# A change to a kernel

A Trainium2 kernel in raw Bass. Each change is traced through the code before it is run; then its result is given, and at the end why.

## The inputs

From the reference program:

~~~python
D_MODEL = 1024
BATCH = 1
SEQ = 1024
DEPTH = 1
GRID_W = 64
EPS = 1e-6
SSD_HEADS = 16
SSD_HEADDIM = 64
D_SSD = SSD_HEADS * SSD_HEADDIM
SSD_GROUPS = 4
SSD_HPG = SSD_HEADS // SSD_GROUPS
SSD_STATE = 128
SSD_CHUNK = 128
CONV_W = 5
D_XBC = D_SSD + 2 * SSD_GROUPS * SSD_STATE
NA_HEADS = 16
NA_HEADDIM = 64
D_NA = NA_HEADS * NA_HEADDIM
NA_KH = 8
NA_KW = 16
NA_QB = 16
NA_KB = NA_QB + NA_KW
PEER_HEADS = 8
PEER_NKEYS = 128
PEER_EXPERTS = PEER_NKEYS * PEER_NKEYS
PEER_TOPK = 16
PEER_DKEY = 256
PEER_DHALF = PEER_DKEY // 2
PEER_CHUNK = 128
IN_SIZES = (D_SSD, D_XBC, SSD_HEADS, SSD_HEADS, 3 * D_NA, D_MODEL, D_MODEL)
D_IN = sum(IN_SIZES)
IN_OFFSETS = [int(o) for o in np.cumsum(IN_SIZES)[:-1]]
kernel_name = "hybrid_ssd_natten_peer_block"
_drawn_inputs = setup_inputs
def setup_inputs(seed: int = 0) -> dict:
    key = jax.random.key(seed)
    ks = jax.random.split(key, 32)
    f32 = jnp.float32
    nrm = lambda k, shape, s: jax.random.normal(k, shape, f32) * s
    dt0 = jnp.exp(jax.random.uniform(ks[8], (DEPTH, 2, SSD_HEADS), f32) * (np.log(0.1) - np.log(0.001)) + np.log(0.001))
    dt_bias = dt0 + jnp.log(-jnp.expm1(-dt0))
    a_log = jnp.log(jax.random.uniform(ks[9], (DEPTH, 2, SSD_HEADS), f32, 1.0, 16.0))
    return {
        "x": nrm(ks[0], (BATCH, SEQ, D_MODEL), 1.0),
        "c": nrm(ks[1], (BATCH, D_MODEL), 1.0),
        "w_ada": nrm(ks[2], (DEPTH, D_MODEL, 6 * D_MODEL), D_MODEL ** -0.5),
        "b_ada": nrm(ks[3], (DEPTH, 6 * D_MODEL), 0.01),
        "norm1_g": 1.0 + nrm(ks[4], (DEPTH, D_MODEL), 0.05),
        "w_in": nrm(ks[5], (DEPTH, D_MODEL, D_IN), D_MODEL ** -0.5),
        "conv_w": nrm(ks[6], (DEPTH, CONV_W, D_XBC), CONV_W ** -0.5),
        "conv_b": nrm(ks[7], (DEPTH, D_XBC), 0.01),
        "dt_bias_f": dt_bias[:, 0],
        "dt_bias_b": dt_bias[:, 1],
        "a_log_f": a_log[:, 0],
        "a_log_b": a_log[:, 1],
        "d_skip": 1.0 + nrm(ks[10], (DEPTH, SSD_HEADS), 0.1),
        "ssd_norm_g": 1.0 + nrm(ks[11], (DEPTH, D_SSD), 0.05),
        "w_ssd_br": nrm(ks[12], (DEPTH, D_SSD, D_MODEL), D_SSD ** -0.5),
        "na_rpb": nrm(ks[13], (DEPTH, NA_HEADS, 2 * NA_KH - 1, 2 * NA_KW - 1), 0.1),
        "w_na_br": nrm(ks[14], (DEPTH, D_NA, D_MODEL), D_NA ** -0.5),
        "w_out": nrm(ks[15], (DEPTH, D_MODEL, D_MODEL), D_MODEL ** -0.5),
        "norm2_g": 1.0 + nrm(ks[16], (DEPTH, D_MODEL), 0.05),
        "peer_wq": nrm(ks[17], (DEPTH, D_MODEL, PEER_HEADS * PEER_DKEY), D_MODEL ** -0.5),
        "peer_keys": nrm(ks[18], (DEPTH, 2, PEER_NKEYS, PEER_DHALF), PEER_DHALF ** -0.5),
        "peer_u": nrm(ks[19], (DEPTH, PEER_EXPERTS, D_MODEL), D_MODEL ** -0.5),
        "peer_v": nrm(ks[20], (DEPTH, PEER_EXPERTS, D_MODEL), PEER_HEADS ** -0.5),
        "final_g": 1.0 + nrm(ks[21], (D_MODEL,), 0.05),
    }
def setup_inputs(seed=0):
    import zlib
    import numpy as np
    out = dict(_drawn_inputs(seed))
    spreads = {}
    factors = {'b_ada': 3.12, 'conv_b': 6.682, 'd_skip': 4.704, 'ssd_norm_g': 2.842, 'na_rpb': 4.343}
    for name, (base, spread) in spreads.items():
        noise = np.random.default_rng([zlib.crc32(name.encode()), seed]).standard_normal(out[name].shape)
        drawn = base * np.exp(spread * noise) if base else spread * noise
        out[name] = __import__('jax').numpy.asarray(drawn.astype(out[name].dtype))
    for name, factor in factors.items():
        out[name] = (out[name] * factor).astype(out[name].dtype)
    return out
~~~

## The kernel

This version passes the check below. Parts that the changes do not touch are left out, as marked.

~~~python
import numpy as np
import concourse.bass as bass
from concourse import mybir
from contextlib import ExitStack
P = 128
SEQ, DM = 1024, 1024
TT = SEQ // P
KD = DM // P
HALF = 512
GRID_W, GRID_H = 64, SEQ // 64
EPS = 1e-6
SSD_HEADS, HEADDIM, GROUPS, HPG, STATE = 16, 64, 4, 4, 128
CONV_W = 5
D_XBC = DM + 2 * GROUPS * STATE
XBC_BLOCKS = D_XBC // P
NA_HEADS, NA_KH, NA_KW = 16, 8, 16
PAIRS = NA_HEADS // 2
COL_Z, COL_XBC = 0, DM
COL_DT = COL_XBC + D_XBC
COL_QKV = COL_DT + 2 * SSD_HEADS
COL_GATES = COL_QKV + 3 * DM
MODS = 6 * DM
BIAS_ROWS, BIAS_COLS = 17, 128
BIAS_PAD = 48
PAD_ROWS = (BIAS_ROWS + 1) // 2
SLOTS = 16
MASKED = -1.0e30
PEER_HEADS, NKEYS, TOPK, DHALF = 8, 128, 16, 128
QW = PEER_HEADS * 2 * DHALF
PICKS = PEER_HEADS * TOPK
LOWEST = -3.0e38
def build_program(nc, a, out):
    f32, f32r = mybir.dt.float32, mybir.dt.float32r
    def scratch(name, shape):
        return nc.dram_tensor(name, shape, f32).ap()
    mod_scr = scratch("mod_scr", [MODS])
# ... lines 37 to 42 left out
    with top:
        def opener(ctx):
            def sb(name, shape, dt=f32):
                return ctx.enter_context(nc.sbuf_tensor(name, shape, dt))
            return sb
        def banks(ctx, name, n):
            return ctx.enter_context(nc.psum_tensor(name, [P, n * HALF], f32))
        stored = nc.alloc_semaphore(name="out_stored")
        held = []
        def sem(name):
            held.append(nc.alloc_semaphore(name=name))
            return held[-1]
        def retire_semaphores():
            nc.clear_and_free_semaphores(held)
            nc.all_engine_barrier()
            held.clear()
# ... lines 59 to 61 left out
        with mid:
# ... lines 63 to 68 left out
            X = sbm("X", [P, TT, DM])
            y_rstd = sbm("y_rstd", [P, TT])
            scan = ExitStack()
            with scan:
                sbs = opener(scan)
                BT = sbs("BT", [P, GROUPS, SEQ])
                CT = sbs("CT", [P, GROUPS, SEQ])
# ... lines 76 to 91 left out
def stage_condition(nc, a, opener, banks, sem, consts, xs, whole, n1, cT, mod_scr):
    ALU, ACT = mybir.AluOpType, mybir.ActivationFunctionType
    ident, upto, since, after, before, ones = consts
    ROWS = 3 * KD
    ctx = ExitStack()
    with ctx:
# ... lines 98 to 119 left out
        def ev_count(k, by_act):
            return sum((i % 3 == 1) == by_act for i in range(k + 1))
        with nc.Block() as block:
            @block.sync
            def _(sp):
                w_ada = a["w_ada"][0].rearrange("(k p) n -> p k n", p=P)
                x_v = a["x"][0].rearrange("(t p) d -> p t d", p=P)
                sp.dma_start(c_rows[:, :], a["c"].rearrange("a (k p) -> (a k) p", p=P)).then_inc(s_small, 16)
                sp.dma_start(rows[0:KD, :], a["norm1_g"][0].rearrange("(k p) -> k p", p=P)).then_inc(s_small, 16)
                sp.dma_start(rows[KD:, :], a["b_ada"][0, 0:2 * DM].rearrange("(r p) -> r p", p=P)).then_inc(s_small, 16)
                for i in range(2):
                    sp.dma_start(xs[:, 4 * i:4 * i + 4, :], x_v[:, 4 * i:4 * i + 4, :]).then_inc(s_x[i], 16)
                for k in range(KD):
                    sp.dma_start(ada[:, k, :], w_ada[:, k, 0:2 * DM]).then_inc(s_ada[k], 16)
            @block.gpsimd
            def _(pool):
                nc.gpsimd.memset(ident[:, :], 0.0).then_inc(const_zero, 1)
                for m in (upto, since, after, before):
                    nc.gpsimd.memset(m[:, :], 1.0).then_inc(const_zero, 1)
                nc.gpsimd.memset(ones[:, :], 1.0).then_inc(const_zero, 1)
                pool.wait_ge(const_zero, 6)
                nc.gpsimd.affine_select(out=ident[:, :], in_=ident[:, :], compare_op=ALU.not_equal, fill=1.0,
                                        base=0, pattern=[[-1, P]], channel_multiplier=1).then_inc(const_done, 1)
                for m, sign, op in ((upto, -1, ALU.is_ge), (since, 1, ALU.is_ge), (after, 1, ALU.is_gt), (before, -1, ALU.is_gt)):
                    nc.gpsimd.affine_select(out=m[:, :], in_=m[:, :], compare_op=op, fill=0.0, base=0,
                                            pattern=[[-sign, P]], channel_multiplier=sign).then_inc(const_done, 1)
# ... lines 146 to 206 left out
            def _(pe):
# ... lines 208 to 213 left out
                for k in range(KD):
# ... lines 215 to 219 left out
                    if k >= 3:
                        o = k - 3
                        pe.wait_ge(ev_act if o % 3 == 1 else ev_dve, ev_count(o, o % 3 == 1))
                    for t in range(TT):
                        last = nc.tensor.transpose(ps_n[k % 3][:, t * P:(t + 1) * P], xs[:, t, k * P:(k + 1) * P], ident[:, :])
                    last.then_inc(tr_done, 1)
def stage_project(nc, a, opener, banks, sem, w_in, ident, ones, n1, cT, X, BT, CT, dt, dA, mod_scr, rpb_scr):
    f32r = mybir.dt.float32r
    ALU, ACT = mybir.AluOpType, mybir.ActivationFunctionType
    NH2 = 2 * SSD_HEADS
    RW, RS = 2, 2
    DT_BLOCK = 0
    ctx = ExitStack()
    with ctx:
# ... lines 234 to 249 left out
        AC = 4 * DM // XBC_BLOCKS
        MB = 4 * DM // P
# ... lines 252 to 268 left out
        with nc.Block() as block:
            @block.sync
            def _(sp):
                def load_x(b):
                    sp.dma_start(w_x[:, b % RW, :, :], w_in[:, :, COL_XBC + b * P:COL_XBC + (b + 1) * P]).then_inc(s_wx[b % RW], 16)
                def load_ada(b):
                    c0 = 2 * DM + b * AC
                    sp.dma_start(ada[:, b % 2, :, :], w_ada[:, :, c0:c0 + AC]).then_inc(s_ada[b % 2], 16)
# ... lines 277 to 279 left out
                sp.dma_start(taps_rows[CONV_W * XBC_BLOCKS:, :], a["conv_b"][0].rearrange("(b p) -> b p", p=P)).then_inc(s_small, 16)
                sp.dma_start(dt_bias[:, 0:SSD_HEADS], a["dt_bias_f"][0].partition_broadcast(P)).then_inc(s_small, 16)
                sp.dma_start(dt_bias[:, SSD_HEADS:], a["dt_bias_b"][0].partition_broadcast(P)).then_inc(s_small, 16)
                sp.dma_start(a_exp[:, 0:SSD_HEADS], a["a_log_f"][0].partition_broadcast(P)).then_inc(s_small, 16)
                sp.dma_start(a_exp[:, SSD_HEADS:], a["a_log_b"][0].partition_broadcast(P)).then_inc(s_small, 16)
                sp.dma_start(w_dt[:, :, :], w_in[:, :, COL_DT:COL_DT + NH2]).then_inc(s_small, 16)
                load_ada(0)
# ... lines 287 to 294 left out
                sp.wait_ge(rows_done, 1)
                sp.dma_start(mod_scr[2 * DM:].rearrange("(r p) -> r p", p=P), mod_rows[:, :]).then_inc(s_modw, 16)
                sp.wait_ge(s_modw, 32)
            @block.gpsimd
# ... lines 299 to 322 left out
                def split_hi(b):
                    act.wait_ge(s_wx[b % RW], 16 * (b // RW + 1))
                    if b >= RS:
                        act.wait_ge(x_mm, b - RS + 1)
                    nc.scalar.activation(w_parts[0][:, b % RS, :, :], w_x[:, b % RW, :, :], ACT.Copy).then_inc(hi_done, 1)
# ... lines 328 to 367 left out
                def split_lo(b):
                    v.wait_ge(s_wx[b % RW], 16 * (b // RW + 1))
                    v.wait_ge(hi_done, b + 2)
                    if b >= RS:
                        v.wait_ge(x_mm, b - RS + 1)
                    nc.vector.tensor_tensor(w_parts[1][:, b % RS, :, :], w_x[:, b % RW, :, :], w_parts[0][:, b % RS, :, :],
                                            ALU.subtract).then_inc(lo_done, 1)
# ... lines 375 to 467 left out
def exact_products(nc, bank, stationary, moving, ks):
    for k in ks:
        for n, (left, right) in enumerate(((0, 0), (0, 1), (1, 0))):
            last = nc.tensor.matmul(bank, stationary(left, k), moving(right, k), start=(k == 0 and n == 0), stop=(k == KD - 1 and n == 2))
    return last
def stage_gates(nc, opener, banks, sem, w_in, n1, zg_scr):
    f32r = mybir.dt.float32r
    ALU, ACT = mybir.AluOpType, mybir.ActivationFunctionType
    cols = [COL_Z, COL_Z + HALF] + [COL_GATES + i * HALF for i in range(4)]
    CB, KH = len(cols), KD // 2
    RP, RS = KD + KH, 4
    ctx = ExitStack()
    with ctx:
        sb = opener(ctx)
        w = sb("w_z", [P, 2, KH, HALF])
        parts = [sb(f"w_z_{part}", [P, RP, HALF], f32r) for part in ("hi", "lo")]
# ... lines 484 to 488 left out
        def wait_used(engine, q):
            n, k = divmod(q, KD)
            if q >= 0:
                if k < KD - 1:
                    engine.wait_ge(used, n * (KD - 1) + k + 1)
                else:
                    engine.wait_ge(mm_done, (n + 1) * TT)
        with nc.Block() as block:
            @block.sync
            def _(sp):
                def load(u):
                    n, half = divmod(u, 2)
                    sp.dma_start(w[:, half, :, :], w_in[:, half * KH:(half + 1) * KH, cols[n]:cols[n] + HALF]).then_inc(s_w[half], 16)
# ... lines 502 to 515 left out
            def _(act):
                def split_hi(n, k):
                    q = n * KD + k
                    act.wait_ge(s_w[k // KH], 16 * (n + 1))
                    wait_used(act, q - RP)
                    nc.scalar.activation(parts[0][:, q % RP, :], w[:, k // KH, k % KH, :], ACT.Copy).then_inc(hi_done, 1)
                for k in range(KD):
                    split_hi(0, k)
                for m in range(CB * TT):
                    n, t = divmod(m, TT)
                    act.wait_ge(mm_done, m + 1)
                    if m >= RS:
                        act.wait_ge(s_st[m % RS], 16 * (m // RS))
                    nc.scalar.activation(staged[:, m % RS, :], ps[m % 4][:, :], ACT.Silu if n < 2 else ACT.Sigmoid).then_inc(act_done, 1)
                    if n + 1 < CB and t in (3, 4):
                        for k in range((t - 3) * KH // 2, (t - 2) * KH // 2):
# ... lines 532 to 536 left out
            def _(v):
                for q in range(CB * KD):
                    n, k = divmod(q, KD)
                    v.wait_ge(s_w[k // KH], 16 * (n + 1))
                    v.wait_ge(hi_done, q + 1)
                    wait_used(v, q - RP)
                    nc.vector.tensor_tensor(parts[1][:, q % RP, :], w[:, k // KH, k % KH, :], parts[0][:, q % RP, :],
                                            ALU.subtract).then_inc(lo_done, 1)
# ... lines 545 to 559 left out
def stage_attention(nc, a, opener, banks, sem, w_in, ident, n1, rpb_scr, na_scr):
    f32 = mybir.dt.float32
    ALU, ACT, AX = mybir.AluOpType, mybir.ActivationFunctionType, mybir.AxisListType
    UPP = 2 * TT
    UNITS = PAIRS * UPP
    f32r = mybir.dt.float32r
    SPAN = NA_KH * GRID_W + GRID_W
# ... lines 567 to 570 left out
    GROUP = (("v", 0), ("v", 1), ("t", 0), ("q", 0), ("t", 1), ("q", 1), ("k", 0), ("k", 1))
    items = [(g, i) for g, (kind, _) in enumerate(GROUP) for i in range(4 if kind == "t" else 8)]
    cost = [0.25 if GROUP[g][0] == "t" else 1.0 for g, _ in items]
    parts = [[] for _ in range(UPP)]
# ... lines 575 to 577 left out
    KINDS = "vqk"
    SPLIT_AFTER = (1, 5, 7)
# ... lines 580 to 582 left out
    with ctx:
# ... lines 584 to 589 left out
        V = sb("V", [P, 2, TT, P])
        bias = sb("bias", [P, 2, SLOTS, GRID_W])
        colmask = sb("colmask", [P, GRID_W])
        S = sb("S", [P, 2, SPAN])
        PT = sb("PT", [P, 2, 5, P])
# ... lines 595 to 597 left out
        O = sb("O", [P, 2, TT, HEADDIM])
# ... lines 599 to 611 left out
        def groups_before(p):
            return p * len(GROUP)
        def wait_for_split(engine, c):
            engine.wait_ge(s_w[c % 2], 16 * (c // 2 + 1))
            if c >= 2:
                engine.wait_ge(proj_mm, groups_before((c - 2) // 3) + SPLIT_AFTER[(c - 2) % 3] + 1)
        with nc.Block() as block:
            @block.sync
            def _(sp):
                def load_w(c):
                    p, kind = divmod(c, 3)
                    if p < PAIRS:
                        if c >= 2:
                            sp.wait_ge(lo_done, c - 1)
                        c0 = COL_QKV + "qkv".index(KINDS[kind]) * DM + p * P
                        sp.dma_start(w[:, c % 2, :, :], w_in[:, :, c0:c0 + P]).then_inc(s_w[c % 2], 16)
                def load_bias(h):
                    for r in range(2):
                        src = rpb_scr[h, 1 - r:1 - r + SLOTS, :, :].rearrange("s q k -> q s k")
                        sp.dma_start(bias[r * GRID_W:(r + 1) * GRID_W, h % 2, :, :], src).then_inc(s_bias[h % 2], 16)
# ... lines 632 to 671 left out
                def proj_evac(p, g):
                    kind, half = GROUP[g]
                    n = groups_before(p) + g
                    act.wait_ge(proj_mm, n + 1)
                    if kind == "t":
                        dst, src = V[:, p % 2, 4 * half:4 * half + 4, :], ps_j[n % 2][:, :].rearrange("p (t n) -> p t n", t=4)
                    else:
                        whole = dict(q=qT[:, p % 2, :], k=kT[:, p % 2, :], v=vT[:, :])[kind]
                        dst, src = whole[:, half * HALF:(half + 1) * HALF], ps_j[n % 2][:, :]
                    nc.scalar.activation(dst, src, ACT.Copy).then_inc(proj_ev, 1)
                def probs_evac(u):
                    j = u % TT
                    act.wait_ge(pt_mm, u + 1)
                    if u >= 2:
                        act.wait_ge(pv_done, u - 1)
                    nc.scalar.activation(PT[:, u % 2, 0:4, :], ps_p[:, 0:HALF].rearrange("p (b n) -> p b n", b=4), ACT.Copy).then_inc(pt_ev, 1)
                    if inner[j]:
                        nc.scalar.activation(PT[0:GRID_W, u % 2, 4, :], ps_p[0:GRID_W, HALF:HALF + P], ACT.Copy).then_inc(pt_ev2, 1)
                def split_hi(c):
                    if c < 3 * PAIRS:
                        wait_for_split(act, c)
                        nc.scalar.activation(w_parts[0][:, c % 2, :, :], w[:, c % 2, :, :], ACT.Copy).then_inc(hi_done, 1)
# ... lines 694 to 717 left out
                def scale_out(u):
                    p, s = divmod(u, UPP)
                    hh, j = divmod(s, TT)
                    v.wait_ge(exp_done, u + 1)
                    nc.vector.reciprocal(rinv[:, u % 2:u % 2 + 1], rsum[:, u % 2:u % 2 + 1]).then_inc(rinv_done, 1)
                    v.wait_ge(pv_done, u + 1)
                    v.wait_ge(rinv_done, u + 1)
                    if j == 0 and p >= 1:
                        v.wait_ge(s_out[hh], 16 * p)
                    nc.vector.tensor_scalar(O[:, hh, j, :], ps_o,
                                            rinv[:, u % 2:u % 2 + 1], None, ALU.mult).then_inc(o_done, 1)
                def split_lo(c):
                    if c < 3 * PAIRS:
                        wait_for_split(v, c)
                        v.wait_ge(hi_done, c + 1)
                        nc.vector.tensor_tensor(w_parts[1][:, c % 2, :, :], w[:, c % 2, :, :], w_parts[0][:, c % 2, :, :],
                                                ALU.subtract).then_inc(lo_done, 1)
# ... lines 735 to 763 left out
            def _(pe):
                def project(p, part):
                    for g, i in part:
                        kind, half = GROUP[g]
# ... lines 768 to 789 left out
                for u in range(UNITS + 1):
# ... lines 791 to 805 left out
                    if u >= 1:
# ... lines 807 to 809 left out
                        if t >= 1:
                            pe.wait_ge(pt_ev, t)
                            pe.wait_ge(pt_ev2, inner_before(t)) if inner_before(t) else None
                        if inner[j] and t >= 1:
                            pe.wait_ge(o_done, t)
# ... lines 815 to 839 left out
def stage_ssd(nc, a, opener, banks, sem, consts, X, BT, CT, dt, dA, zg_scr, y_rstd):
    f32 = mybir.dt.float32
    ALU, ACT, AX = mybir.AluOpType, mybir.ActivationFunctionType, mybir.AxisListType
    ident, upto, since, after, before, ones = consts
    H, GP = SSD_HEADS, HPG * HEADDIM
    UNITS = TT * GROUPS
    TAB = TT * H
    ctx = ExitStack()
    with ctx:
# ... lines 849 to 860 left out
        E = sb("E", [P, 2, HPG, P])
        cb = sb("cb", [P, 2, P])
        M = sb("M", [P, 2, 2, HPG, P])
        off = sb("off", [P, 2, GP])
        skip = sb("skip", [P, GP])
        Y = sb("Y", [P, DM])
# ... lines 867 to 883 left out
        def by_head(t, n=H, w=HEADDIM):
            return t.unsqueeze(2).broadcast_to([P, n, w])
        def heads(t):
            return t.rearrange("p (h e) -> p h e", e=HEADDIM)
        with nc.Block() as block:
            @block.sync
            def _(sp):
                sp.dma_start(d_skip[:, :], a["d_skip"][0].partition_broadcast(P)).then_inc(s_skip, 16)
                for c in range(TT):
                    if c >= 2:
                        sp.wait_ge(gated, c - 1)
                    sp.dma_start(z[:, c % 2, :], zg_scr[0, c * P:(c + 1) * P, :]).then_inc(s_z[c % 2], 16)
# ... lines 896 to 899 left out
                def build_rhs(u):
                    c, g = divmod(u, GROUPS)
                    if u >= 2:
                        pool.wait_ge(a_mm, u - 1)
                    for d, mask in ((0, upto), (1, since)):
                        nc.gpsimd.tensor_tensor(rhs[:, u % 2, d, :, :], mask[:, :].unsqueeze(1).broadcast_to([P, HPG, P]),
                                                dA[:, c, d * H + g * HPG:d * H + (g + 1) * HPG].unsqueeze(2).broadcast_to([P, HPG, P]),
                                                ALU.mult).then_inc(rhs_done, 1)
                def scale_x(c):
                    if c >= 2:
                        pool.wait_ge(y_mm, (c - 1) * GROUPS)
                    for d in range(2):
                        nc.gpsimd.tensor_tensor(heads(x_dt[:, c % 2, d, :]), heads(X[:, c, :]), by_head(dt[:, c, d * H:(d + 1) * H]),
                                                ALU.mult).then_inc(xdt_done, 1)
                def scale_for_state(c):
                    if c < TT - 1:
                        pool.wait_ge(w_done, 2)
                        if c >= 1:
                            pool.wait_ge(fst_mm, c)
                        nc.gpsimd.tensor_tensor(heads(xf_state[:, :]), heads(X[:, c, :]), by_head(w_state[:, 0, c, :]),
                                                ALU.mult).then_inc(xf_done, 1)
# ... lines 921 to 952 left out
                def scale_xb(n):
                    c = TT - 1 - n
                    if n >= 2:
                        v.wait_ge(bst_mm, n - 1)
                    nc.vector.tensor_tensor(heads(xb_state[:, n % 2, :]), heads(X[:, c, :]), by_head(w_state[:, 1, c, :]), ALU.mult).then_inc(xb_done, 1)
# ... lines 958 to 1034 left out
            def _(pe):
# ... lines 1036 to 1046 left out
                def states(c, x_src, done):
                    for g in range(GROUPS):
                        last = nc.tensor.matmul(ps_st[:, g * GP:(g + 1) * GP], Bt[:, c, g * STATE:(g + 1) * STATE],
                                                x_src[:, g * GP:(g + 1) * GP], start=True, stop=True)
                    last.then_inc(done, 1)
# ... lines 1052 to 1058 left out
                def decays(u):
                    pe.wait_ge(rhs_done, 2 * u + 2)
                    if u >= 2:
                        pe.wait_ge(e_done, u - 1)
                    nc.tensor.matmul(ps_a[u % 2][:, :], after[:, :], rhs[:, u % 2, 0, :, :].rearrange("p h l -> p (h l)"), start=True, stop=False)
                    nc.tensor.matmul(ps_a[u % 2][:, :], before[:, :], rhs[:, u % 2, 1, :, :].rearrange("p h l -> p (h l)"),
                                     start=False, stop=True).then_inc(a_mm, 1)
                def scores(u):
                    c, g = divmod(u, GROUPS)
                    if u:
                        pe.wait_ge(cb_read, 2 * u)
                    nc.tensor.matmul(ps_cb[:, 0:P], BT[:, g, c * P:(c + 1) * P], CT[:, g, c * P:(c + 1) * P],
                                     start=True, stop=True).then_inc(cb_mm, 1)
# ... lines 1072 to 1074 left out
                for u in range(UNITS):
# ... lines 1076 to 1079 left out
                    if g == 0:
                        pe.wait_ge(fwd_done, c) if c else pe.wait_ge(zero_done, 2)
                    if u:
                        pe.wait_ge(off_read, 2 * u)
# ... lines 1084 to 1102 left out
def stage_merge(nc, a, opener, banks, sem, ident, X, y_rstd, zg_scr, na_scr, mix_scr):
    f32r = mybir.dt.float32r
    ALU, ACT = mybir.AluOpType, mybir.ActivationFunctionType
    ctx = ExitStack()
    with ctx:
# ... lines 1108 to 1113 left out
        RI = 2
# ... lines 1115 to 1120 left out
        RW = len(w_slots)
# ... lines 1122 to 1128 left out
        with nc.Block() as block:
            @block.sync
            def _(sp):
                def load(t):
                    rows = slice(t * P, (t + 1) * P)
                    sp.dma_start(o_in[:, t % RI, :], na_scr[rows, :]).then_inc(s_in[t % RI], 16)
                    for i in range(2):
                        sp.dma_start(gates[:, t % RI, i, :], zg_scr[1 + i, rows, :]).then_inc(s_in[t % RI], 16)
                sp.dma_start(g_rows[:, :], a["ssd_norm_g"][0].rearrange("(k p) -> k p", p=P)).then_inc(s_g, 16)
                for n in range(2 * KD):
                    if n >= RW:
                        sp.wait_ge(w_lo_done, n - RW + 1)
                    rows = slice((n % KD) * P, (n % KD + 1) * P)
                    sp.dma_start(w_slots[n % RW], a["w_ssd_br" if n < KD else "w_na_br"][0, rows, :]).then_inc(s_w[n % RW], 16)
                    if n == 0:
                        load(0)
# ... lines 1145 to 1157 left out
                def weights_hi(i):
                    for k in range(KD):
                        n = i * KD + k
                        act.wait_ge(s_w[n % RW], 16 * (n // RW + 1))
                        nc.scalar.activation(w_hi[:, i, k, :], w_slots[n % RW], ACT.Copy).then_inc(w_hi_done, 1)
# ... lines 1163 to 1177 left out
                def weights_lo(i):
                    for k in range(KD):
                        n = i * KD + k
                        v.wait_ge(s_w[n % RW], 16 * (n // RW + 1))
                        v.wait_ge(w_hi_done, n + 1)
                        nc.vector.tensor_tensor(w_lo[:, i, k, :], w_slots[n % RW], w_hi[:, i, k, :], ALU.subtract).then_inc(w_lo_done, 1)
# ... lines 1184 to 1216 left out
            def _(pe):
                pe.wait_ge(s_g, 16)
                nc.tensor.transpose(ps_b[0][:, 0:KD], g_rows[:, :], ident[0:KD, 0:KD]).then_inc(g_mm, 1)
                def turn(t):
                    pe.wait_ge(s_in[t % RI], 48 * (t // RI + 1))
                    for i, src in ((0, X[:, t, :]), (1, o_in[:, t % RI, :])):
                        if t:
                            pe.wait_ge(t_lo, 2 * (t - 1) + i + 1)
                        for k in range(KD):
                            last = nc.tensor.transpose(ps_t[i][:, k * P:(k + 1) * P], src[:, k * P:(k + 1) * P], ident[:, :])
                        last.then_inc(t_mm, 1)
                turn(0)
                pe.wait_ge(g_ev, 1)
                for t in range(TT):
                    for i in range(2):
                        if 1 <= t < TT - 1 and i == 1:
                            turn(t + 1)
                        pe.wait_ge(t_lo, 2 * t + i + 1)
# ... lines 1235 to 1238 left out
                        for h in range(2):
                            cols = slice(h * HALF, (h + 1) * HALF)
                            last = exact_products(nc, ps_b[i][:, cols], lambda part, k: inT[part][:, i, k, :],
                                                  lambda part, k: w_hi[:, i, k, cols] if part == 0 else w_lo[:, i, k, cols], range(KD))
                        last.then_inc(b_mm, 1)
                    if t == 0:
                        turn(1)
def stage_peer(nc, a, opener, banks, sem, ident, mod_scr, mix_scr, out, s_out):
    f32, u32 = mybir.dt.float32, mybir.dt.uint32
    ALU, ACT, AX = mybir.AluOpType, mybir.ActivationFunctionType, mybir.AxisListType
    RU, RV, RD, RH, RI = 4, 4, 4, 3, 3
    ctx = ExitStack()
    with ctx:
# ... lines 1252 to 1255 left out
        keysT = sb("keysT", [P, 2, P])
        gate1 = sb("gate1", [P, DM])
        shift2 = sb("shift2", [P, DM])
        gain2 = sb("gain2", [P, DM])
        gate2 = sb("gate2", [P, DM])
        final_g = sb("final_g", [P, DM])
        h = sb("h", [P, RH, DM])
        n2 = sb("n2", [P, 2, DM])
# ... lines 1264 to 1285 left out
        e_f = sb("e_f", [P, 2, TOPK])
        top = sb("top", [P, PEER_HEADS, TOPK])
        gates = sb("gatesF", [P, 2, PEER_HEADS, TOPK])
        gsum = sb("gsum", [P, 1])
        idx = sb("idx", [P, RI, PICKS], u32)
        dots = sb("dots", [P, PICKS])
        weight = sb("weight", [P, PICKS])
        acc = banks(ctx, "acc", 2)
        ps_A = banks(ctx, "ps_A", 2)
        ps_B = banks(ctx, "ps_B", 2)
        ps_C = banks(ctx, "ps_C", 2)
        s_wo, s_wq = [sem("f_wo0"), sem("f_wo1")], [sem("f_wq0"), sem("f_wq1")]
        s_keys, s_rows, s_mix = sem("f_keys"), sem("f_rows"), sem("f_mix")
        s_h = [sem(f"f_h{i}") for i in range(RH)]
        s_u = [sem(f"f_u{i}") for i in range(RU)]
        s_v = [sem(f"f_v{i}") for i in range(RV)]
        iota_done, iota_ready, gain_done, keys_mm, keys_ev = (
            sem("f_iota"), sem("f_iota16"), sem("f_gain"), sem("f_keysmm"), sem("f_keysev"))
        step_mm, step_ev, h_done, mean_done, root_done, n2_done, topk_done = (
            sem("f_step"), sem("f_ev"), sem("f_hd"), sem("f_mean"), sem("f_root"), sem("f_n2"), sem("f_topk"))
        u_used, v_used, diag_done, act_done, weight_done, shifted, exp_done = (
            sem("f_uused"), sem("f_vused"), sem("f_diag"), sem("f_act"), sem("f_weight"), sem("f_shift"), sem("f_exp"))
        acc_read, fin_mean, fin_root, fin_done, chain = (
            sem("f_accread"), sem("f_fmean"), sem("f_froot"), sem("f_fin"), sem("f_chain"))
        STEPS = ("mixT", "project", "n2T", "query0", "qT0", "score0", "query1", "qT1", "score1")
        BANKS = dict(mixT=ps_A, project=ps_B, n2T=ps_A, query0=ps_C, qT0=ps_A, score0=ps_C, query1=ps_B, qT1=ps_A, score1=ps_B)
        EVACS = tuple(s for s in STEPS if s != "project")
        PE_SLOT = dict(mixT=1, project=4, n2T=25, query0=29, qT0=41, score0=44, query1=47, qT1=59, score1=62)
        PART_SLOTS, PARTS = 3, 4
        H_SLOT, ROOT_SLOT, N_SLOT, TOPK_SLOT = 15, 18, 20, 48
        EXP_AT, GELU_AT, WEIGHT_AT = 1, 1, 3
        LAG = 24
        ROUTE_PARTS = 4
        PHASES = range(-1, TT + 1)
        def slots(i):
            return range(PICKS if i < TT else LAG + 5)
        def lagging(i, j):
            n = i * PICKS + j - LAG
            return (n, n // PICKS, n % PICKS) if 0 <= n < TT * PICKS else (None, None, None)
        def route_parts(i, j):
            parts = []
            if i == -1 and j >= TOPK_SLOT and j < TOPK_SLOT + ROUTE_PARTS:
                parts.append((0, 0, j - TOPK_SLOT))
            if i == 0 and j < ROUTE_PARTS * (PEER_HEADS - 1):
                parts.append((0, 1 + j // ROUTE_PARTS, j % ROUTE_PARTS))
            if 0 <= i < TT - 1 and j >= TOPK_SLOT and (j - TOPK_SLOT) % 2 == 0:
                part = (j - TOPK_SLOT) // 2
                if part < PEER_HEADS * ROUTE_PARTS:
                    parts.append((i + 1, part // ROUTE_PARTS, part % ROUTE_PARTS))
            return parts
        def exps(i, j):
            n = i * PICKS + j - EXP_AT
            return [(t, hd) for t, hd, part in route_parts(n // PICKS, n % PICKS) if part == ROUTE_PARTS - 1]
        def head_after(i, j, slots_after):
            n = i * PICKS + j - slots_after + 1
            if n > 0 and n % TOPK == 0 and n <= TT * PICKS:
                return divmod(n // TOPK - 1, PEER_HEADS)
            return None
        def steps_done(t, name):
            return len(STEPS) * t + STEPS.index(name) + 1
        def heads_done(t, hd):
            return PEER_HEADS * t + hd + 1
        def evacs_done(t, name):
            return len(EVACS) * t + EVACS.index(name) + 1
        with nc.Block() as block:
            @block.sync
            def _(sp):
                def load_mixed(t):
                    sp.dma_start(mixed[:, :], mix_scr[t * P:(t + 1) * P, :]).then_inc(s_mix, 16)
                def load_x(t):
                    sp.dma_start(h[:, t % RH, :], a["x"][0, t * P:(t + 1) * P, :]).then_inc(s_h[t % RH], 16)
                load_mixed(0)
                load_x(0)
                for half in range(2):
                    cols = slice(half * HALF, (half + 1) * HALF)
                    sp.dma_start(w_out[:, :, cols], a["w_out"][0].rearrange("(k p) n -> p k n", p=P)[:, :, cols]).then_inc(s_wo[half], 16)
                for i, row in enumerate((gate1, shift2, gain2, gate2)):
                    sp.dma_start(row[:, :], mod_scr[(2 + i) * DM:(3 + i) * DM].partition_broadcast(P)).then_inc(s_rows, 16)
                sp.dma_start(tmp[:, :], a["norm2_g"][0].partition_broadcast(P)).then_inc(s_rows, 16)
                sp.dma_start(final_g[:, :], a["final_g"].partition_broadcast(P)).then_inc(s_rows, 16)
                sp.dma_start(keys[:, :, :], a["peer_keys"][0].rearrange("z n d -> n z d")).then_inc(s_keys, 16)
                for half in range(2):
                    cols = slice(half * DM, (half + 1) * DM)
                    sp.dma_start(w_q[:, :, cols], a["peer_wq"][0].rearrange("(k p) n -> p k n", p=P)[:, :, cols]).then_inc(s_wq[half], 16)
                for i in PHASES:
                    t = i + 2
                    if t < TT:
                        sp.wait_ge(step_mm, steps_done(t - 1, "mixT"))
                        load_mixed(t)
                    if i >= 1:
                        sp.wait_ge(fin_done, i)
                        sp.dma_start(out[0, (i - 1) * P:i * P, :], tmp[:, :]).then_inc(s_out, 16)
                    if t < TT:
                        load_x(t)
                sp.wait_ge(s_out, 16 * TT)
            @block.gpsimd
            def _(pool):
                nc.gpsimd.iota(iota_i[:, :], pattern=[[1, TOPK]], base=0, channel_multiplier=0).then_inc(iota_done, 1)
                def gather(table, ring, r, t, j, done):
                    pool.indirect_dma_start(ring[:, r, :], None, table,
                                            bass.IndirectOffsetOnAxis(ap=idx[:, t % RI, j:j + 1], axis=0)).then_inc(done, 16)
                for i in range(TT + 1):
                    for j in slots(i):
# ... lines 1389 to 1393 left out
                        if i < TT:
                            if j % TOPK == 0:
                                pool.wait_ge(topk_done, heads_done(i, j // TOPK))
                            n = i * PICKS + j
                            if n >= RU:
# ... lines 1399 to 1401 left out
            def _(act):
                act.wait_ge(keys_mm, 1)
                nc.scalar.activation(keysT[:, :, :], ps_C[:, 0:2 * P].rearrange("p (z n) -> p z n", z=2), ACT.Copy).then_inc(keys_ev, 1)
                def evacuate(t, name):
                    act.wait_ge(step_mm, steps_done(t, name))
                    src = BANKS[name]
                    if name in ("mixT", "n2T"):
                        dst = inT[:, :, :].rearrange("p k n -> p (k n)")
                    elif name in ("qT0", "qT1"):
                        dst = qT[:, :, :].rearrange("p k n -> p (k n)")
                    else:
                        half = int(name[-1])
                        dst = qs[:, half * DM:(half + 1) * DM]
                        if name == "query0" and t:
                            act.wait_ge(topk_done, PEER_HEADS * t)
                    nc.scalar.activation(dst, src[:, :], ACT.Copy).then_inc(step_ev, 1)
                events = {PE_SLOT[s] + (PART_SLOTS * (PARTS - 1) + 2 if s in ("query0", "query1") else 2): s for s in EVACS}
                for i in PHASES:
                    t = i + 1
                    for j in slots(i):
                        for tr, hd in exps(i, j):
                            act.wait_ge(shifted, heads_done(tr, hd))
                            g = gates[:, tr % 2, hd, :]
                            nc.scalar.activation(g, g, ACT.Exp).then_inc(exp_done, 1)
                        after = head_after(i, j, GELU_AT)
                        if after:
                            tu, hd = after
# ... lines 1429 to 1432 left out
                        if n is not None:
                            if jv % TOPK == 0:
                                act.wait_ge(weight_done, heads_done(tv, jv // TOPK))
                            if n >= RD:
                                act.wait_ge(v_used, n - RD + 1)
                            nc.scalar.activation(diag[:, n % RD, :], ident[:, :], ACT.Copy, scale=weight[:, jv:jv + 1]).then_inc(diag_done, 1)
                        if j == LAG + 2 and i >= 1:
                            act.wait_ge(fin_mean, i)
                            nc.scalar.activation(stat[:, 1:2], stat[:, 1:2], ACT.Sqrt).then_inc(fin_root, 1)
                        if t < TT:
                            if j in events:
                                evacuate(t, events[j])
                            if j == ROOT_SLOT:
                                act.wait_ge(mean_done, t + 1)
                                nc.scalar.activation(stat[:, 0:1], stat[:, 0:1], ACT.Sqrt).then_inc(root_done, 1)
            @block.vector
            def _(v):
                links = [0]
                def link(ins):
                    links[0] += 1
                    ins.then_inc(chain, 1)
                    v.wait_ge(chain, links[0])
                v.wait_ge(iota_done, 1)
                link(nc.vector.tensor_copy(iota16[:, :], iota_i[:, :]))
                v.wait_ge(s_rows, 96)
                link(nc.vector.scalar_tensor_tensor(out=gain2[:, :], in0=gain2[:, :], scalar=1.0, in1=tmp[:, :], op0=ALU.add, op1=ALU.mult))
                def residual(t):
                    ht = h[:, t % RH, :]
                    v.wait_ge(step_mm, steps_done(t, "project"))
                    link(nc.vector.tensor_tensor(n2[:, t % 2, :], ps_B[:, :], gate1[:, :], ALU.mult))
                    v.wait_ge(s_h[t % RH], 16 * (t // RH + 1))
                    nc.vector.tensor_tensor(ht, ht, n2[:, t % 2, :], ALU.add).then_inc(h_done, 1)
                    v.wait_ge(h_done, t + 1)
                    link(nc.vector.tensor_tensor_reduce(out=junk[:, :], in0=ht, in1=ht, scale=1.0, scalar=0.0, op0=ALU.mult, op1=ALU.add,
                                                        accum_out=stat[:, 0:1]))
                    nc.vector.tensor_scalar(stat[:, 0:1], stat[:, 0:1], 1.0 / DM, EPS, ALU.mult, ALU.add).then_inc(mean_done, 1)
                def second_norm(t):
                    v.wait_ge(root_done, t + 1)
                    link(nc.vector.reciprocal(stat[:, 0:1], stat[:, 0:1]))
                    link(nc.vector.scalar_tensor_tensor(out=n2[:, t % 2, :], in0=h[:, t % RH, :], scalar=stat[:, 0:1], in1=gain2[:, :],
                                                        op0=ALU.mult, op1=ALU.mult))
                    nc.vector.tensor_tensor(n2[:, t % 2, :], n2[:, t % 2, :], shift2[:, :], ALU.add).then_inc(n2_done, 1)
                    v.wait_ge(n2_done, t + 1)
                def top16(values, spare, val, ind):
                    link(nc.vector.max(val[:, 0:8], values))
                    link(nc.vector.max_index(ind[:, 0:8], val[:, 0:8], values))
                    link(nc.vector.match_replace(spare, val[:, 0:8], values, LOWEST))
                    link(nc.vector.max(val[:, 8:16], spare))
                    link(nc.vector.max_index(ind[:, 8:16], val[:, 8:16], spare))
                def route(t, hd, part):
                    if part < 2:
                        if hd % (PEER_HEADS // 2) == 0 and part == 0:
                            v.wait_ge(step_ev, evacs_done(t, "score0" if hd == 0 else "score1"))
                        b = 2 * hd + part
                        top16(qs[:, b * P:(b + 1) * P], rest[:, :], best[:, part, :], where[:, part, :])
                    elif part == 2:
                        best_pairs(hd)
                    else:
                        experts(t, hd)
                def best_pairs(hd):
                    link(nc.vector.tensor_copy(where_f[:, :, :], where[:, :, :]))
                    link(nc.vector.tensor_tensor(cand[:, :, :], best[:, 0, :].unsqueeze(2).broadcast_to([P, TOPK, TOPK]),
                                                 best[:, 1, :].unsqueeze(1).broadcast_to([P, TOPK, TOPK]), ALU.add))
                    top16(cand[:, :, :].rearrange("p a b -> p (a b)"), cand2[:, :], top[:, hd, :], pos[:, :])
                def experts(t, hd):
# ... lines 1498 to 1508 left out
                    ins = nc.vector.scalar_tensor_tensor(out=idx[:, t % RI, hd * TOPK:(hd + 1) * TOPK], in0=e_f[:, 0, :],
                                                         scalar=float(NKEYS), in1=e_f[:, 1, :], op0=ALU.mult, op1=ALU.add)
                    ins.then_inc(topk_done, 1)
                    v.wait_ge(topk_done, heads_done(t, hd))
                    if t >= 2:
                        v.wait_ge(weight_done, heads_done(t - 2, hd))
                    nc.vector.tensor_tensor(gates[:, t % 2, hd, :], top[:, hd, :], top[:, hd, 0:1].broadcast_to([P, TOPK]),
                                            ALU.subtract).then_inc(shifted, 1)
                def weigh(t, hd):
                    g = gates[:, t % 2, hd, :]
                    picks = slice(hd * TOPK, (hd + 1) * TOPK)
                    v.wait_ge(exp_done, heads_done(t, hd))
                    link(nc.vector.tensor_reduce(gsum[:, :], g, AX.X, ALU.add))
                    link(nc.vector.reciprocal(gsum[:, :], gsum[:, :]))
                    v.wait_ge(act_done, heads_done(t, hd))
                    if t:
                        v.wait_ge(diag_done, (t - 1) * PICKS + (hd + 1) * TOPK)
                    nc.vector.scalar_tensor_tensor(out=weight[:, picks], in0=dots[:, picks], scalar=gsum[:, 0:1], in1=g,
                                                   op0=ALU.mult, op1=ALU.mult).then_inc(weight_done, 1)
                    v.wait_ge(weight_done, heads_done(t, hd))
                def finish_sum(t):
                    ht = h[:, t % RH, :]
                    v.wait_ge(v_used, (t + 1) * PICKS)
                    if t:
                        v.wait_ge(s_out, 16 * t)
                    nc.vector.tensor_tensor(tmp[:, :], acc[:, :], gate2[:, :], ALU.mult).then_inc(acc_read, 1)
                    v.wait_ge(acc_read, t + 1)
                    link(nc.vector.tensor_tensor(ht, ht, tmp[:, :], ALU.add))
                    link(nc.vector.tensor_tensor_reduce(out=junk[:, :], in0=ht, in1=ht, scale=1.0, scalar=0.0, op0=ALU.mult, op1=ALU.add,
                                                        accum_out=stat[:, 1:2]))
                    nc.vector.tensor_scalar(stat[:, 1:2], stat[:, 1:2], 1.0 / DM, EPS, ALU.mult, ALU.add).then_inc(fin_mean, 1)
                def finish_norm(t):
                    v.wait_ge(fin_root, t + 1)
                    link(nc.vector.reciprocal(stat[:, 1:2], stat[:, 1:2]))
                    nc.vector.scalar_tensor_tensor(out=tmp[:, :], in0=h[:, t % RH, :], scalar=stat[:, 1:2], in1=final_g[:, :],
                                                   op0=ALU.mult, op1=ALU.mult).then_inc(fin_done, 1)
                    v.wait_ge(fin_done, t + 1)
                for i in PHASES:
                    t = i + 1
                    for j in slots(i):
                        after = head_after(i, j, WEIGHT_AT)
                        if after:
                            weigh(*after)
                        if i >= 1 and j == LAG:
                            finish_sum(i - 1)
                        if i >= 1 and j == LAG + 4:
                            finish_norm(i - 1)
                        if 0 <= i < TT:
# ... lines 1557 to 1562 left out
                        if t < TT:
                            if j in (H_SLOT, N_SLOT) and 0 <= i:
                                v.wait_ge(u_used, i * PICKS + j + 1)
                            if j == H_SLOT:
                                residual(t)
                            if j == N_SLOT:
                                second_norm(t)
                        for part in route_parts(i, j):
                            route(*part)
            @block.tensor
            def _(pe):
# ... lines 1574 to 1578 left out
                def transposes(bank, src, t, name):
                    for k in range(KD):
                        last = nc.tensor.transpose(bank[:, k * P:(k + 1) * P], src[:, k * P:(k + 1) * P], ident[:, :])
                    last.then_inc(step_mm, 1)
                def columns(bank, part, w, c0):
                    half, ks = part // 2, part % 2
                    c0 += half * HALF
                    for k in range(ks * KD // 2, (ks + 1) * KD // 2):
                        last = nc.tensor.matmul(bank[:, half * HALF:(half + 1) * HALF], inT[:, k, :], w[:, k, c0:c0 + HALF],
                                                start=(k == 0), stop=(k == KD - 1))
                    if part == PARTS - 1:
                        last.then_inc(step_mm, 1)
                def run(t, name, part):
                    bank = BANKS[name]
                    if name == "mixT":
                        pe.wait_ge(s_mix, 16 * (t + 1))
                        if t:
                            pe.wait_ge(step_ev, evacs_done(t - 1, "score1"))
                        transposes(bank, mixed[:, :], t, name)
                    elif name == "project":
                        if part == 0:
                            pe.wait_ge(step_ev, evacs_done(t, "mixT"))
                        if part in (0, 2):
                            pe.wait_ge(s_wo[part // 2], 16)
# ... lines 1603 to 1606 left out
                    elif name in ("query0", "query1"):
                        if part == 0:
                            pe.wait_ge(step_ev, evacs_done(t, "n2T"))
                            pe.wait_ge(h_done, t + 1)
                            pe.wait_ge(s_wq[int(name[-1])], 16)
# ... lines 1612 to 1616 left out
                    else:
                        half = int(name[-1])
                        pe.wait_ge(step_ev, evacs_done(t, "qT0" if half == 0 else "qT1"))
                        for b in range(KD):
                            last = nc.tensor.matmul(bank[:, b * P:(b + 1) * P], qT[:, b, :], keysT[:, b % 2, :], start=True, stop=True)
# ... lines 1622 to 1643 left out
_INS = ["x", "c", "w_ada", "b_ada", "norm1_g", "w_in", "conv_w", "conv_b", "dt_bias_f", "dt_bias_b", "a_log_f", "a_log_b",
        "d_skip", "ssd_norm_g", "w_ssd_br", "na_rpb", "w_na_br", "w_out", "norm2_g", "peer_wq", "peer_keys", "peer_u",
        "peer_v", "final_g"]
def kernel(**inputs):
# ... lines 1648 to 1651 left out
    for name in _INS:
        arr = np.ascontiguousarray(inputs[name])
        arrays[f"in_{name}"] = arr
        args[name] = nc.dram_tensor(f"in_{name}", arr.shape, mybir.dt.from_np(arr.dtype), kind="ExternalInput").ap()
    out = nc.dram_tensor("out", (1, SEQ, DM), mybir.dt.float32, kind="ExternalOutput").ap()
# ... lines 1657 to 1660 left out
~~~

## The check

Each version is built for the chip and then run in the instruction-level simulator with its race detector on. The run must end, and the outputs must be finite and agree with the reference within bounds. A version can fail by a data race, a semaphore race, a deadlock, NaN or inf, wrong values, a read of memory that it has not written, or a refusal by the build. The simulator fills memory that was never written with NaN and refuses most reads of bytes that still belong to an earlier tile.

## Change 1, to the kernel above

~~~diff
--- before.py
+++ after.py
@@ -1295,6 +1295,7 @@
         ps_B = banks(ctx, "ps_B", 2)
         ps_C = banks(ctx, "ps_C", 2)
         s_wo, s_wq = [sem("f_wo0"), sem("f_wo1")], [sem("f_wq0"), sem("f_wq1")]
+        s_end_rows = sem("f_endrows")
         s_keys, s_rows, s_mix = sem("f_keys"), sem("f_rows"), sem("f_mix")
         s_h = [sem(f"f_h{i}") for i in range(RH)]
         s_u = [sem(f"f_u{i}") for i in range(RU)]
@@ -1310,11 +1311,11 @@
         STEPS = ("mixT", "project", "n2T", "query0", "qT0", "score0", "query1", "qT1", "score1")
         BANKS = dict(mixT=ps_A, project=ps_B, n2T=ps_A, query0=ps_C, qT0=ps_A, score0=ps_C, query1=ps_B, qT1=ps_A, score1=ps_B)
         EVACS = tuple(s for s in STEPS if s != "project")
-        PE_SLOT = dict(mixT=1, project=4, n2T=25, query0=29, qT0=41, score0=44, query1=47, qT1=59, score1=62)
+        PE_SLOT = dict(mixT=1, project=4, n2T=25, query0=29, qT0=41, score0=44, query1=66, qT1=78, score1=81)
         PART_SLOTS, PARTS = 3, 4
-        H_SLOT, ROOT_SLOT, N_SLOT, TOPK_SLOT = 15, 18, 20, 48
+        H_SLOT, ROOT_SLOT, N_SLOT, TOPK_SLOT = 15, 18, 21, 56
         EXP_AT, GELU_AT, WEIGHT_AT = 1, 1, 3
-        LAG = 24
+        LAG = 20
         ROUTE_PARTS = 4
         PHASES = range(-1, TT + 1)
         def slots(i):
@@ -1326,8 +1327,8 @@
             parts = []
             if i == -1 and j >= TOPK_SLOT and j < TOPK_SLOT + ROUTE_PARTS:
                 parts.append((0, 0, j - TOPK_SLOT))
-            if i == 0 and j < ROUTE_PARTS * (PEER_HEADS - 1):
-                parts.append((0, 1 + j // ROUTE_PARTS, j % ROUTE_PARTS))
+            if i == 0 and j % 2 == 0 and j // 2 < ROUTE_PARTS * (PEER_HEADS - 1):
+                parts.append((0, 1 + j // 2 // ROUTE_PARTS, j // 2 % ROUTE_PARTS))
             if 0 <= i < TT - 1 and j >= TOPK_SLOT and (j - TOPK_SLOT) % 2 == 0:
                 part = (j - TOPK_SLOT) // 2
                 if part < PEER_HEADS * ROUTE_PARTS:
@@ -1359,14 +1360,15 @@
                 for half in range(2):
                     cols = slice(half * HALF, (half + 1) * HALF)
                     sp.dma_start(w_out[:, :, cols], a["w_out"][0].rearrange("(k p) n -> p k n", p=P)[:, :, cols]).then_inc(s_wo[half], 16)
-                for i, row in enumerate((gate1, shift2, gain2, gate2)):
+                for i, row in enumerate((gate1, shift2, gain2)):
                     sp.dma_start(row[:, :], mod_scr[(2 + i) * DM:(3 + i) * DM].partition_broadcast(P)).then_inc(s_rows, 16)
                 sp.dma_start(tmp[:, :], a["norm2_g"][0].partition_broadcast(P)).then_inc(s_rows, 16)
-                sp.dma_start(final_g[:, :], a["final_g"].partition_broadcast(P)).then_inc(s_rows, 16)
                 sp.dma_start(keys[:, :, :], a["peer_keys"][0].rearrange("z n d -> n z d")).then_inc(s_keys, 16)
                 for half in range(2):
                     cols = slice(half * DM, (half + 1) * DM)
                     sp.dma_start(w_q[:, :, cols], a["peer_wq"][0].rearrange("(k p) n -> p k n", p=P)[:, :, cols]).then_inc(s_wq[half], 16)
+                sp.dma_start(gate2[:, :], mod_scr[5 * DM:6 * DM].partition_broadcast(P)).then_inc(s_end_rows, 16)
+                sp.dma_start(final_g[:, :], a["final_g"].partition_broadcast(P)).then_inc(s_end_rows, 16)
                 for i in PHASES:
                     t = i + 2
                     if t < TT:
@@ -1412,8 +1414,8 @@
                     else:
                         half = int(name[-1])
                         dst = qs[:, half * DM:(half + 1) * DM]
-                        if name == "query0" and t:
-                            act.wait_ge(topk_done, PEER_HEADS * t)
+                        if t:
+                            act.wait_ge(topk_done, heads_done(t - 1, (half + 1) * PEER_HEADS // 2 - 1))
                     nc.scalar.activation(dst, src[:, :], ACT.Copy).then_inc(step_ev, 1)
                 events = {PE_SLOT[s] + (PART_SLOTS * (PARTS - 1) + 2 if s in ("query0", "query1") else 2): s for s in EVACS}
                 for i in PHASES:
@@ -1454,7 +1456,7 @@
                     v.wait_ge(chain, links[0])
                 v.wait_ge(iota_done, 1)
                 link(nc.vector.tensor_copy(iota16[:, :], iota_i[:, :]))
-                v.wait_ge(s_rows, 96)
+                v.wait_ge(s_rows, 64)
                 link(nc.vector.scalar_tensor_tensor(out=gain2[:, :], in0=gain2[:, :], scalar=1.0, in1=tmp[:, :], op0=ALU.add, op1=ALU.mult))
                 def residual(t):
                     ht = h[:, t % RH, :]
@@ -1529,6 +1531,7 @@
                 def finish_sum(t):
                     ht = h[:, t % RH, :]
                     v.wait_ge(v_used, (t + 1) * PICKS)
+                    v.wait_ge(s_end_rows, 32)
                     if t:
                         v.wait_ge(s_out, 16 * t)
                     nc.vector.tensor_tensor(tmp[:, :], acc[:, :], gate2[:, :], ALU.mult).then_inc(acc_read, 1)
~~~

### Trace

1. Hunks in order.
- New semaphore `s_end_rows`.
- `PE_SLOT`: query1 47→66, qT1 59→78, score1 62→81. `N_SLOT` 20→21, `TOPK_SLOT` 48→56, `LAG` 24→20.
- `route_parts`: tile 0 heads 1 to 7 go from every slot of phase 0 to every even slot.
- SP: `gate2` and `final_g` leave `s_rows` and are loaded last on `s_end_rows`.
- `evacuate`: the wait before writing `qs` becomes per half, for query and score evacuations.
- `s_rows` wait 96→64.
- `finish_sum` gains `v.wait_ge(s_end_rows, 32)`.

2. Row loads. `s_rows` now receives gate1, shift2, gain2 (3×16) and tmp (16), 64 in all; the wait is 64, the whole total, so no partial DMA can meet it. `gate2` previously had i=3: `mod_scr[5*DM:6*DM]`; the new line has the same slice. `s_end_rows` receives 16+16 and is waited at 32, again the total. The Trainium skill's DMA page says only the full count means landed; both waits use it. Readers: `gate2` is read in `finish_sum` after the wait; `final_g` in `finish_norm`, later on the same engine queue that already passed it. `gate1` and `shift2` are read after the 64. No reader is left uncovered among the printed lines.

3. Can the late loads block SP? They precede the `PHASES` loop, and carry no wait. `finish_sum` first runs in phase 1, so vector only waits for issued DMAs.

4. Route slots. Phase -1: head 0 parts at j=56..59. Phase 0: part index j//2 from 0 to 27, j=0..54; head hd has its last part at j = 8(hd-1)+6 = 8hd-2 (head 1 at 6, head 4 at 30, head 7 at 54). Tile 1 head 0 starts at 56, so no overlap and order stays tile-major, as `heads_done` needs. Later phases: part 31 at j=56+62=118, below 128, so all 32 parts exist.
Gather in phase 0 needs `heads_done(0, j // TOPK)` at j=16hd; 8hd-2 is earlier for hd≥1, and head 0 came in phase -1. No circular wait with the picks vector consumes.

5. Are the scores there when routed? score0: PE 44, event 46, route at 56. score1: PE 81, event 83. Head 4 starts at 56+32=88 in the middle phases, and at 24 of phase 0 for tile 0, whose score1 event was slot 83 of phase -1. Both `step_ev` waits in `route` point backwards in slots.

6. Step order on PE: mixT 1, project 4..13, n2T 25, query0 29..38, qT0 41, score0 44, query1 66..75, qT1 78, score1 81. It follows `STEPS`, so the `step_mm` counts hold. Events: query0 29+9+2=40, query1 77, qT1 80, score1 83; `EVACS` order also holds, and no two steps share an event slot. All are below 128, so phase -1 runs them too.
Banks: query1 in `ps_B` follows project, whose reader `residual` is behind `h_done`, waited at query part 0. `inT` must survive until 75; its next write is the mixT evacuation of the next phase, after mixT's transposes, which wait on `score1`. Some `run` waits are left out (1603 to 1606, 1612 to 1616); the diff does not touch them.

7. Is the weaker `qs` wait enough? For half 0, `heads_done(t-1, 3)` = 8(t-1)+4; heads 0..3 read b=0..7, columns 0..1023, exactly half 0. For half 1, `heads_done(t-1, 7)` = 8t; heads 4..7 read columns 1024..2047. Each head's `top16` reads are linked before its `topk_done`. For t=1: query0 event at slot 40 of phase 0 needs head 3, done at slot 22; query1 event at 77 needs head 7, done at slot 54. For t=4: both groups finished by 118 of the previous phase. Score evacuations wait the same already-met counts. PE's reads of `qs` in the previous tile precede through `step_mm`. Protection and progress are both shown.

8. `LAG` = 20 against weight production. `weigh` for head hd runs at n%16==0 with n=i·128+j-2, slot 16hd+18. The first diag of that head is at 16hd+20 and waits `weight_done`; 18 is earlier. `gelu` at 16hd+16 precedes `weigh`. `exp` for tile 0 head hd runs at 8hd-1, well before. Head 7: weigh at slot 2 of the next phase, diag of jv=112 at slot 4. Reuse of `weight` waits `diag_done` for (t-1, 16hd+15), issued at slot 16hd+35 of the earlier phase (or, for head 7, slot 19 of phase t, ahead of weigh slot 2 of phase t+1). No wait points forward.

9. End of a tile. Last pick n=i·128-1 is at slot 19; `finish_sum` at 20 waits `v_used` i·128. Vector before slot 20 needs gathers up to slot 19; pool's v gathers there wait on earlier PE slots. ACT slot 18 needs `mean_done` from vector slot 15, itself behind project at 13. The next tile's acc matmul at slot 20 must follow `acc_read`; that PE wait lies in left-out lines, and nothing about its key is guessed. Fin root is ACT 22, `finish_norm` vector 24. In phase TT, slots are range(25), including 24, so the last store's `fin_done` occurs.

10. `finish_sum` (20) now comes before `second_norm` (21), reversing the old order. Does shared scratch clash? `second_norm` uses stat[:, 0:1], n2 and gain2; `finish_sum` uses tmp, stat[:, 1:2], junk and h[(i-1)%3]. `second_norm` reads h[(i+1)%3], a different slot of three. ACT's roots are at 18 and 22, on separate columns, so no wait crosses. `junk` is written earlier by `residual`, which is linked. If the unprinted dot step (1557 to 1562) also writes it, that cannot be judged from the print, but `finish_sum` stays separated from the previous slot by the linked add, whose place just before its reduce is unchanged.
At N_SLOT, `u_used` i·128+22 is waited after slot 21's pick work, so n2's old readers from phase i-1 are done. Phase -1 skips that wait by `0 <= i`.

11. Rings. `idx` has three tiles: writing tile t in phase t-1 from slot 56 follows `finish_sum(t-2)` at slot 20, which has all `v_used` through tile t-2, so tile t-3's gathers have been consumed. `gates` reuse waits `weight_done` for t-2. `h` reload waits `fin_done`. A shorter lag only frees v picks earlier.

12. Weighing: all slots point backwards, counts match totals, and no new operand or large space appears. The riskiest new access is query1's evacuation into `qs` half 1 while tile routing continues; `heads_done(t - 1, (half + 1) * PEER_HEADS // 2 - 1)` closes it. What remains is the left-out PE and vector lines around `LAG`. Forecast: passes.

Verdict before the run: it passes the check (chance of passing: 91 in 100).

### Result

The version passed the check.

## Why change 1 passed

A near version deadlocked:

~~~text
DeadlockException: Deadlock detected!
simulate(): machine quiescent with 24 timeline(s) still parked — deadlock:
  core 0 I-13585: parked on SemWait { wait: SyncWait { sync_type: semaphore, id: 125, ant_name: Some("f_step"), wait_mode: sem_ge_imm, wait_value: Some(19), wait_reg: None }, receive_overhead_ns: 0 }
  core 0 I-14074: parked on SemWait { wait: SyncWait { sync_type: semaphore, id: 133, ant_name: Some("f_vused"), wait_mode: sem_ge_imm, wait_value: Some(44), wait_reg: None }, receive_overhead_ns: 8 }
[cut]
~~~

From that version to this one:

~~~diff
--- before.py
+++ after.py
@@ -1325,12 +1325,9 @@
             return (n, n // PICKS, n % PICKS) if 0 <= n < TT * PICKS else (None, None, None)
         def route_parts(i, j):
-            half = ROUTE_PARTS * (PEER_HEADS // 2)
             parts = []
             if i == -1 and j >= TOPK_SLOT and j < TOPK_SLOT + ROUTE_PARTS:
                 parts.append((0, 0, j - TOPK_SLOT))
-            if i == 0:
-                for part in range(ROUTE_PARTS, 2 * half):
-                    if j == (3 * (part - ROUTE_PARTS) if part < half else 3 * (half - ROUTE_PARTS) + 2 * (part - half)):
-                        parts.append((0, part // ROUTE_PARTS, part % ROUTE_PARTS))
+            if i == 0 and j % 2 == 0 and j // 2 < ROUTE_PARTS * (PEER_HEADS - 1):
+                parts.append((0, 1 + j // 2 // ROUTE_PARTS, j // 2 % ROUTE_PARTS))
             if 0 <= i < TT - 1 and j >= TOPK_SLOT and (j - TOPK_SLOT) % 2 == 0:
                 part = (j - TOPK_SLOT) // 2
~~~

The easiest place to break is vector's routing order around slot 56. `best`, `where` and the count in `topk_done` are shared by all heads. `experts` increments `topk_done`, then the same queue runs `v.wait_ge(topk_done, heads_done(t, hd))`, so heads must finish tile by tile. Here `if i == 0 and j % 2 == 0 and j // 2 < ROUTE_PARTS * (PEER_HEADS - 1):` puts tile 0's last part at j=54, and tile 1 starts at `TOPK_SLOT` = 56.

The near version spaced heads 1 to 3 by three slots and later heads by two: head 6 ended at 58 and head 7 at 66. Tile 1 head 0 ended at 62. There `topk_done` held 7 heads plus this one, 8, while the wait asks for `heads_done(1, 0)` = 9. The ninth increment sits behind that wait on the same queue.

The message fits: likely ACT stops at slot 63 on `shifted`, before diag n=43, so `f_vused` stays at 43 and a wait for 44 parks. The `f_step` wait for 19 is likely SP's for tile 2's `mixT`. The rule comes from the code; the message does not name vector's wait.

On a chip. No chip run of this version is shown, and a pass in the simulator leaves that open.

The trace in hindsight. The forecast was right. Step 4 decided it: "no overlap and order stays tile-major, as `heads_done` needs", with tile 0 ending at 54 against 56. One slip in step 8 does no harm: it moves only head 7's last diag into phase t, but head 6's is there too, at slot 3 (16·6+35 = 131), still ahead of its weigh at slot 114. Recounted: head ends 8hd-2, `qs` counts 8(t-1)+4 and 8t, weigh at 16hd+18, diag at 16hd+20, events at 40, 43, 46, 77, 80, 83. Step 12 ranked the `qs` evacuation as riskiest, while the near run points at the routing order of step 4. Steps 6, 9 and 10 leaned on left-out lines (`run`, the PE pick loop, vector's dot step); the pass settles for the simulator that the new `LAG` and the later `query1` slots work with them.

To carry over. When routing slots are respaced across tiles, compute the last slot of the earlier tile and the first of the next: a shared count that the same queue then waits on deadlocks if a later tile's head finishes first.
